# A change to a kernel

A Trainium2 kernel in Tile for eight cores. Each change is traced through the code before it is run; then its result is given, and at the end why.

## The inputs

From the reference program:

~~~python
D_MODEL = 2048
BATCH = 1
SEQ = 512
DEPTH = 1
GRID_W = 64
CTX_LEN = 256
CHUNK = 128
ROWS_PER_CHUNK = CHUNK // GRID_W
MIX_W = D_MODEL
A_WIDTH = MIX_W // 2
A_HEADS = 8
A_HEAD_DIM = A_WIDTH // A_HEADS
B_WIDTH = MIX_W - A_WIDTH
B_HEADS = 4
B_DV = B_WIDTH // B_HEADS
B_DK = B_DV // 2
B_KEY_W = B_HEADS * B_DK
GATE_RANK = 16
GATE_TAU = 16.0
FFN_HIDDEN = -(-8 * D_MODEL // (3 * 256)) * 256
P_IN = 2 * A_WIDTH + 2 * B_KEY_W + 2 * B_WIDTH + 2 * GATE_RANK
EPS = 1e-6
kernel_name = 'hybrid_gmlp_gla_prefix_dit'
_drawn_inputs = setup_float32
def setup_float32(seed: int = 0) -> dict:
    key = jax.random.key(0)
    ks = iter(jax.random.split(key, 32))
    f32 = jnp.float32
    def nrm(shape, scale=1.0):
        return jax.random.normal(next(ks), shape, f32) * scale
    def gain(shape):
        return 1.0 + nrm(shape, 0.05)
    L = DEPTH
    return {
        'x': nrm((BATCH, SEQ, D_MODEL)),
        'c': nrm((BATCH, D_MODEL)),
        'ctx': nrm((BATCH, CTX_LEN, D_MODEL)),
        'c_ctx': nrm((D_MODEL,)),
        'w_mod': nrm((L, D_MODEL, 6 * D_MODEL), 0.5 * D_MODEL ** -0.5),
        'b_mod': nrm((L, 6 * D_MODEL), 0.01),
        'g_pre_mix': gain((L, D_MODEL)),
        'g_post_mix': gain((L, D_MODEL)),
        'g_pre_ffn': gain((L, D_MODEL)),
        'g_post_ffn': gain((L, D_MODEL)),
        'w_in': nrm((L, D_MODEL, P_IN), D_MODEL ** -0.5),
        'gmlp_ln_g': gain((L, A_WIDTH)),
        'gmlp_ln_b': nrm((L, A_WIDTH), 0.01),
        'gmlp_ws': nrm((L, A_HEADS, CHUNK, CHUNK), CHUNK ** -0.5),
        'gmlp_bs': gain((L, A_HEADS, CHUNK)),
        'gla_wd2_fwd': nrm((L, GATE_RANK, B_KEY_W), GATE_RANK ** -0.5),
        'gla_bd_fwd': nrm((L, B_KEY_W), 0.1),
        'gla_wd2_bwd': nrm((L, GATE_RANK, B_KEY_W), GATE_RANK ** -0.5),
        'gla_bd_bwd': nrm((L, B_KEY_W), 0.1),
        'gla_out_g': gain((L, B_WIDTH)),
        'w_out': nrm((L, MIX_W, D_MODEL), MIX_W ** -0.5),
        'w_ffn_in': nrm((L, D_MODEL, 2 * FFN_HIDDEN), D_MODEL ** -0.5),
        'w_ffn_out': nrm((L, FFN_HIDDEN, D_MODEL), FFN_HIDDEN ** -0.5),
    }
def setup_float32(seed=0):
    import zlib
    import numpy as np
    out = dict(_drawn_inputs(seed))
    spreads = {}
    factors = {'ctx': 2.773,
     'c_ctx': 4.233,
     'b_mod': 3.519,
     'g_post_mix': 3.499,
     'g_pre_ffn': 2.853,
     'g_post_ffn': 3.79,
     'gmlp_ln_g': 6.208,
     'gmlp_ln_b': 64.0,
     'gmlp_bs': 6.447,
     'gla_wd2_fwd': 3.473,
     'gla_bd_fwd': 8.0,
     'gla_wd2_bwd': 2.837,
     'gla_bd_bwd': 8.0,
     'gla_out_g': 6.951}
    for name, (base, spread) in spreads.items():
        noise = np.random.default_rng([zlib.crc32(name.encode()), seed]).standard_normal(out[name].shape)
        drawn = base * np.exp(spread * noise) if base else spread * noise
        out[name] = __import__('jax').numpy.asarray(drawn.astype(out[name].dtype))
    for name, factor in factors.items():
        out[name] = (out[name] * factor).astype(out[name].dtype)
    return out
def setup_inputs():
    return {k: jnp.asarray(v).astype(jnp.bfloat16) for k, v in setup_float32(0).items()}
~~~

## The kernel

This version passes the check below.

~~~python
import numpy as np
import concourse.bass as bass
from concourse import mybir
BF = mybir.dt.bfloat16
F32 = mybir.dt.float32
AF = mybir.ActivationFunctionType
OP = mybir.AluOpType
ORDERED = {mybir.EngineType.Activation, mybir.EngineType.SP, mybir.EngineType.Pool, mybir.EngineType.PE}
RG = [list(range(8))]
D = 2048
KT = 16
EPS = 1e-6
CLAMP = 38.0
HID = 704
DBG = {}
def input_shard_spec():
    return {"w_ffn_out": (None, ("core_a", "core_b", "hbm"), None)}
def _decay_tables():
    t = np.arange(128)
    tabs = np.zeros((128, 2, 640), np.float32)
    for d in range(2):
        def span(lo, hi):
            return ((t >= lo) & (t < hi)).astype(np.float32)
        for i in range(128):
            if d == 0:
                a = span(i + 1, 64) if i < 64 else span(64, i + 1)
                s = (i // 64) * 64
                b = span(i + 1, s + 32) if i < s + 32 else span(s + 32, i + 1)
                iq, ik = span(0, i + 1), span(i + 1, 128)
                m = (i // 32) * 32 + 16
                dd = span(m, i + 1) if i >= m else -span(i + 1, m)
            else:
                a = span(64, i) if i >= 64 else span(i, 64)
                s = (i // 64) * 64
                b = span(s + 32, i) if i >= s + 32 else span(i, s + 32)
                iq, ik = span(i, 128), span(0, i)
                m = (i // 32) * 32 + 16
                dd = span(i, m) if i < m else -span(m, i)
            tabs[:, d, i] = a
            tabs[:, d, 128 + i] = b
            tabs[:, d, 256 + i] = iq
            tabs[:, d, 384 + i] = ik
            tabs[:, d, 512 + i] = dd
    return tabs / 16.0
def _consts():
    ident = np.eye(128, dtype=np.float32)
    j = np.arange(128)[:, None]
    i = np.arange(128)[None, :]
    maskf = (j <= i).astype(np.float32)
    maskb = (j >= i).astype(np.float32)
    sel = np.zeros((128, 8, 128), np.float32)
    for R in range(8):
        for a in range(16):
            for g in range(8):
                sel[16 * R + a, g, 8 * a + g] = 1.0
    tot = np.full((128, 1), 1.0 / 16.0, np.float32)
    pad = np.zeros((128, 1), np.float32)
    rep = np.zeros((128, 128), np.float32)
    e5 = np.zeros((128, 128), np.float32)
    for p in range(32):
        rep[p, np.arange(128) % 32 == p] = 1.0
    for m in range(4):
        e5[m, 32 * m:32 * m + 32] = 1.0
    e5[4, 64:96] = 1.0
    return np.concatenate(
        [ident, rep, e5, _decay_tables().reshape(128, -1), tot, pad,
         maskf, maskb, sel.reshape(128, -1)], axis=1)
C_ID, C_REP, C_E5, C_TAB = 0, 128, 256, 384
C_TOT = C_TAB + 1280
C_MF = C_TOT + 2
C_SEL = C_MF + 256
C_W = C_SEL + 1024
class Mem:
    def __init__(self, pool):
        self.pool, self.n = pool, 0
    def at(self, off, shape, dt, name):
        return self.pool.tile(list(shape), dt, name=name, tag=name, offset=off)
def kernel(tc, ins, outs):
    import ml_dtypes
    nc = tc.nc
    out = outs[0]
    bf = ml_dtypes.bfloat16
    ctab = nc.inline_tensor(_consts().astype(bf), name="ctab")
    gm = np.zeros((128, 256), np.float32)
    for p in range(128):
        gm[p, 0:128][np.arange(128) // 8 == p // 8] = 1.0
    for p in range(8):
        gm[p, 128:256][np.arange(128) % 8 == p] = 1.0
    gtab = nc.inline_tensor(gm, name="gtab")
    ps_tab = np.zeros((8, 8, 128), np.float32)
    for r in range(8):
        ps_tab[r, [2 * (r // 2), 2 * (r // 2) + 1], :] = 1.0
    pstab = nc.inline_tensor(ps_tab.astype(bf), name="pstab")
    pid = nc.sync.partition_id()
    dma = nc.sync.dma_start
    with tc.sbuf_pool(name="small", bufs=1) as sm, tc.sbuf_pool(name="big", bufs=1) as bigp, \
            tc.psum_pool(name="psum", bufs=8) as pp, tc.manual_schedule(engines=ORDERED):
        def ps(shape, dt=F32):
            return pp.tile(list(shape), dt, name="ps", tag="ps")
        def t(shape, dt, name, bufs=None):
            if bufs:
                return sm.tile(list(shape), dt, name=name, tag=name, bufs=bufs)
            return sm.tile(list(shape), dt, name=name, tag=name)
        big = Mem(bigp)
        mm = nc.tensor.matmul
        R1 = 0
        R2 = R1 + 22528
        R3 = R2 + 22528
        R4 = R3 + 24576
        R5 = R4 + 32768
        R6 = R5 + 40960
        R7 = R6 + 16384
        wm2 = big.at(R4, [128, 4, KT, 256], BF, "wm2")
        xT = big.at(R3, [128, KT, 768], BF, "xT")
        win = big.at(R2, [128, KT, 544], BF, "win")
        wug = big.at(R7, [128, KT, 256], BF, "wug")
        wm1 = [[big.at(R5 + 8192 * kh + 4096 * m, [128, 8, 256], BF, "wm1%d%d" % (kh, m)) for m in range(2)] for kh in range(2)]
        xg = [big.at(R5 + 16384 + 6144 * q, [128, 8, 4, 96], BF, "xg%d" % q) for q in range(4)]
        xown = big.at(R1, [96, D], BF, "xown")
        junk = big.at(R1 + 4096, [96, 1024], BF, "junk")
        junk2 = big.at(R1 + 6144, [96, 1024], BF, "junk2")
        azs = [big.at(R1 + 8192 + 2048 * i, [128, 2, 256], F32, "az%d" % i) for i in range(3)]
        dT = big.at(R1 + 14336, [128, 768], BF, "dT")
        xsb = [big.at(R1 + 15872 + 768 * q, [128, 4, 96], BF, "xsb%d" % q) for q in range(4)]
        cst = t([128, C_W], BF, "cst")
        gcst = t([128, 256], F32, "gcst")
        gmat, rep8 = gcst[:, 0:128], gcst[0:8, 128:256]
        rows = t([40, 128], BF, "rows")
        rowb = t([8, 128], BF, "rowb")
        ident = cst[:, C_ID:C_ID + 128]
        tabs = cst[:, C_TAB:C_TAB + 1280].rearrange("p (d m) -> p d m", d=2)
        wmod = ins["w_mod"]
        bmod = ins["b_mod"]
        xd, cd = ins["x"], ins["ctx"]
        wi = ins["w_in"]
        W_D, W_K, W_VV, W_V, W_Q = 0, 32, 160, 288, 416
        def ldw(dst0, n, src, parts=1):
            kn = KT // parts
            for p in range(parts):
                dma(out=win[:, kn * p:kn * p + kn, dst0:dst0 + n], in_=wi[0, 128 * kn * p:128 * kn * (p + 1), src].rearrange("(k p) c -> p k c", p=128))
        def ldm(kh, m):
            dma(out=wm1[kh][m][:], in_=wmod[0, 1024 * kh:1024 * kh + 1024, bass.ds(pid * 256 + 2048 * m, 256)].rearrange("(k p) c -> p k c", p=128))
        dma(out=xown[0:64, :], in_=xd[0, bass.ds(pid * 64, 64), :])
        dma(out=xown[64:96, :], in_=cd[0, bass.ds(pid * 32, 32), :])
        dma(out=rows[0:16, :], in_=ins["c"][0, :].rearrange("(k p) -> k p", p=128))
        dma(out=rows[16:32, :], in_=ins["c_ctx"][:].rearrange("(k p) -> k p", p=128))
        dma(out=cst[:, 0:384], in_=ctab[:, 0:384])
        ldm(0, 0)
        ldm(0, 1)
        for m in (0, 1):
            dma(out=rowb[2 * m:2 * m + 2, :], in_=bmod[0, bass.ds(pid * 256 + 2048 * m, 256)].rearrange("(h p) -> h p", p=128))
        dma(out=rowb[4:6, :], in_=ins["g_pre_mix"][0, bass.ds(pid * 256, 256)].rearrange("(h p) -> h p", p=128))
        dma(out=rowb[6:7, :], in_=ins["gla_out_g"][:, bass.ds(pid * 128, 128)])
        dma(out=rowb[7:8, :], in_=ins["gmlp_ln_g"][:, bass.ds(pid * 128, 128)])
        ldm(1, 0)
        ldm(1, 1)
        ldw(W_D, 32, slice(5120, 5152))
        wd2s = t([32, 256], BF, "wd2s")
        nc.vector.memset(wd2s[:], 0.0)
        dma(out=wd2s[0:16, 0:128], in_=ins["gla_wd2_fwd"][0, :, bass.ds((pid // 2) * 128, 128)])
        dma(out=wd2s[16:32, 128:256], in_=ins["gla_wd2_bwd"][0, :, bass.ds((pid // 2) * 128, 128)])
        bd = t([1, 256], BF, "bd")
        dma(out=bd[:, 0:128], in_=ins["gla_bd_fwd"][:, bass.ds((pid // 2) * 128, 128)])
        dma(out=bd[:, 128:256], in_=ins["gla_bd_bwd"][:, bass.ds((pid // 2) * 128, 128)])
        ws = t([128, 128], BF, "ws")
        lbrow = t([1, 128], BF, "lbrow")
        bs = t([1, 128], BF, "bs")
        psel = t([8, 128], BF, "psel")
        b2r = t([5, 256], BF, "b2r")
        nc.vector.memset(b2r[:], 1.0)
        g4r = t([4, 256], BF, "g4r")
        nc.vector.memset(g4r[:], 1.0)
        xres = t([128, 4, 256], BF, "xres")
        wout = t([128, 2, D], BF, "wout")
        modT = t([128, 8, 8], F32, "modT")
        mpar = t([128, 4, 256], F32, "mpar")
        ssall = t([8, 512], BF, "ssall")
        eps_t = t([128, 1], F32, "eps_t")
        nc.vector.memset(eps_t[:], EPS)
        half_t = t([128, 4], F32, "half_t")
        nc.vector.memset(half_t[:], -0.5)
        ones_t = t([128, 128], BF, "ones_t")
        nc.vector.memset(ones_t[:], 1.0)
        ones = ones_t[:]
        def rsqrt(dst, src, n=1):
            nc.gpsimd.tensor_tensor(out=dst, in0=src, in1=half_t[0:src.shape[0], 0:n], op=OP.pow)
        c1 = tc.collective(replica_groups=RG, shared_outs=[modT[:], mpar[:], ssall[:]] + [q[:] for q in xg], sems=7)
        cc = c1.__enter__()
        s_mod, s_mp, s_ss = cc.sems[0:3]
        s_x = cc.sems[3:7]
        lnexp = lambda: nc.scalar.preload_act_table_set("natural_log_exp_and_others")
        lnexp()
        ss = t([96, 2], F32, "ss")
        nc.scalar.activation(junk[:], xown[:, 0:1024], AF.Square, accum_out=ss[:, 0:1])
        nc.vector.tensor_tensor_reduce(out=junk2[:], in0=xown[:, 1024:2048], in1=xown[:, 1024:2048], scale=1.0, scalar=0.0, op0=OP.mult, op1=OP.add, accum_out=ss[:, 1:2])
        ms = t([96, 1], F32, "ms")
        nc.vector.tensor_tensor(out=ms[:], in0=ss[:, 0:1], in1=ss[:, 1:2], op=OP.add)
        rs = t([96, 1], F32, "rs")
        nc.scalar.activation(rs[:], ms[:], AF.Ln, scale=1.0 / D, bias=eps_t[0:96, :])
        nc.scalar.activation(rs[:], rs[:], AF.Exp, scale=-0.5)
        diag = t([96, 96], BF, "diag")
        nc.vector.tensor_scalar(out=diag[:], in0=ident[0:96, 0:96], scalar1=rs[:], scalar2=None, op0=OP.mult)
        qA = [big.at(R6 + 512 * d, [128, 4, 64], BF, "qA%d" % d) for d in range(2)]
        qB = [big.at(R6 + 1024 + 512 * d, [128, 4, 2, 32], BF, "qB%d" % d) for d in range(2)]
        kA = [big.at(R6 + 2048 + 1024 * d, [128, 4, 128], BF, "kA%d" % d) for d in range(2)]
        kB = [big.at(R6 + 4096 + 2048 * d, [128, 4, 2, 128], BF, "kB%d" % d) for d in range(2)]
        kD = [big.at(R6 + 8192 + 4096 * d, [128, 4, 4, 128], BF, "kD%d" % d) for d in range(2)]
        pcr = ps([128, 32], BF)
        nc.tensor.transpose(pcr[:], rows[0:32, :], ident[0:32, 0:32])
        cs = t([128, 2, KT], BF, "cs")
        nc.scalar.activation(cs[:].rearrange("p c k -> p (c k)"), pcr[:], AF.Silu)
        lnexp()
        crep = t([128, KT, 32], BF, "crep")
        xch = []
        for q in range(4):
            px = ps([128, 4, 96])
            for k in range(4):
                mm(px[:, k, :], lhsT=xown[:, 128 * (4 * q + k):128 * (4 * q + k) + 128], rhs=diag[:], start=True, stop=True)
            if q % 2 == 0:
                nc.vector.tensor_copy(xsb[q][:], px[:])
            else:
                nc.scalar.copy(xsb[q][:], px[:])
        def send_x(q):
            inc = cc.remote_dma_broadcast_einops(xg[q][:].rearrange("p r k c -> p r (k c)"), xsb[q][:].rearrange("p k c -> p (k c)"), remote_sem=s_x[q], repeat="R p f -> S p R f")
            cc.wait_inc(s_x[q], inc, acquire=[xg[q][:]])
        send_x(0)
        send_x(1)
        prb = ps([128, 8], BF)
        nc.tensor.transpose(prb[:], rowb[:], ident[0:8, 0:8])
        colb = t([128, 8], F32, "colb")
        nc.vector.tensor_copy(colb[:], prb[:])
        pm = [[ps([128, 2]) for h in range(2)] for m in range(2)]
        for kh in range(2):
            for m in (0, 1):
                for h in range(2):
                    for k in range(8):
                        mm(pm[m][h][:], lhsT=wm1[kh][m][:, k, 128 * h:128 * h + 128], rhs=cs[:, :, 8 * kh + k], start=(kh == 0 and k == 0), stop=(kh == 1 and k == 7))
        msend = t([128, 2, 2, 2], F32, "msend")
        b1 = t([128, 2], F32, "b1")
        nc.vector.tensor_scalar(out=b1[:], in0=colb[:, 2:4], scalar1=1.0, scalar2=None, op0=OP.add)
        for h in range(2):
            nc.vector.tensor_scalar(out=msend[:, h, 1, :], in0=pm[0][h][:], scalar1=colb[:, h:h + 1], scalar2=None, op0=OP.add)
            nc.vector.tensor_scalar(out=msend[:, h, 0, :], in0=pm[1][h][:], scalar1=b1[:, h:h + 1], scalar2=colb[:, 4 + h:5 + h], op0=OP.add, op1=OP.mult)
        inc = cc.remote_dma_broadcast_einops(modT[:], msend[:].rearrange("p h s c -> p (h s c)"), remote_sem=s_mod, repeat="R p f -> S p R f")
        cc.wait_inc(s_mod, inc, acquire=[modT[:]])
        send_x(2)
        send_x(3)
        nc.gpsimd.memset(win[0:1, 0, W_K:W_K + 1], 0.0)
        ldw(W_K, 128, bass.ds((pid // 2) * 128 + 2560, 128), 2)
        ldw(W_Q, 128, bass.ds((pid // 2) * 128 + 2048, 128))
        dma(out=cst[:, 384:C_SEL], in_=ctab[:, 384:C_SEL])
        ldw(W_VV, 128, bass.ds(pid * 128 + 3072, 128))
        ldw(W_V, 128, bass.ds(pid * 128 + 1024, 128))
        dma(out=wug[:, :, 0:128], in_=wi[0, :, bass.ds(pid * 128, 128)].rearrange("(k p) c -> p k c", p=128))
        dma(out=wug[:, :, 128:256], in_=wi[0, :, bass.ds(pid * 128 + 4096, 128)].rearrange("(k p) c -> p k c", p=128))
        dma(out=ws[:], in_=ins["gmlp_ws"][0, bass.ds(pid, 1), :, :].rearrange("o i j -> (o i) j"))
        dma(out=lbrow[:], in_=ins["gmlp_ln_b"][:, bass.ds(pid * 128, 128)])
        dma(out=bs[:], in_=ins["gmlp_bs"][0, bass.ds(pid, 1), :])
        dma(out=psel[:], in_=pstab[bass.ds(pid, 1), :, :].rearrange("o a b -> (o a) b"))
        dma(out=gcst[:], in_=gtab[:, :])
        dma(out=cst[:, C_SEL:C_W], in_=ctab[:, C_SEL:C_W])
        dma(out=b2r[0:4, :], in_=bmod[0, 4096:12288].rearrange("(m c) -> m c", c=2048)[:, bass.ds(pid * 256, 256)])
        for m, nm in ((0, "g_post_mix"), (2, "g_pre_ffn"), (3, "g_post_ffn")):
            dma(out=g4r[m:m + 1, :], in_=ins[nm][:, bass.ds(pid * 256, 256)])
        dma(out=xres[:], in_=xd[0].rearrange("(t r a) (g c) -> r (a g) t c", t=4, r=8, g=8)[bass.ds(pid, 1)].rearrange("o p t c -> (o p) t c"))
        for m in range(4):
            dma(out=wm2[:, m, :, :], in_=wmod[0, :, bass.ds(pid * 256 + 2048 * (m + 2), 256)].rearrange("(k p) c -> p k c", p=128))
        dma(out=wout[:, 0, :], in_=ins["w_out"][0, bass.ds(pid * 128, 128), :])
        dma(out=wout[:, 1, :], in_=ins["w_out"][0, bass.ds(pid * 128 + 1024, 128), :])
        for d in range(2):
            for z in (kA, kB, kD):
                nc.gpsimd.memset(z[d][:], 0.0)
        nc.gpsimd.tensor_copy(crep[:], cs[:, 0, :].unsqueeze(2).to_broadcast([128, KT, 32]))
        wd2 = t([128, 256], BF, "wd2")
        pwd = ps([128, 256])
        mm(pwd[:], lhsT=cst[0:32, C_REP:C_REP + 128], rhs=wd2s[:], start=True, stop=True)
        nc.scalar.copy(wd2[:], pwd[:])
        for k in range(KT):
            R, h = k // 2, k % 2
            src = xg[k // 4][:, :, k % 4, :]
            for (c0, c1_, w, s0, s1) in ((0, 256, 1, 64, 96), (256, 768, 0, 0, 64)):
                dst = xT[:, k, c0:c1_].rearrange("p (r c) -> p r c", r=8)
                sc, sh = modT[:, R, 4 * h + w:4 * h + w + 1], modT[:, R, 4 * h + 2 + w:4 * h + 3 + w]
                if w == 0:
                    nc.vector.tensor_scalar(out=dst, in0=src[:, :, s0:s1], scalar1=sc, scalar2=sh, op0=OP.mult, op1=OP.add)
                else:
                    nc.scalar.activation(dst, src[:, :, s0:s1], AF.Identity, scale=sc, bias=sh)
        pdx, pdc = ps([128, 512]), ps([128, 256])
        for kk in range(4):
            for (pd, c0, c1_) in ((pdx, 256, 768), (pdc, 0, 256)):
                for g4 in range(4):
                    k = 4 * kk + g4
                    mm(pd[32 * g4:32 * g4 + 32, :], lhsT=win[:, k, W_D:W_D + 32], rhs=xT[:, k, c0:c1_], start=(kk == 0), stop=(kk == 3), tile_position=(0, 32 * g4))
        nc.scalar.copy(dT[:, 0:256], pdc[:])
        nc.vector.tensor_copy(dT[:, 256:768], pdx[:])
        GOFF = R5
        E1 = [big.at(GOFF + 4096 * d, [128, 4, 4, 128], BF, "E1%d" % d) for d in range(2)]
        EDq = [big.at(GOFF + 8192 + 1024 * d, [128, 4, 128], BF, "EDq%d" % d) for d in range(2)]
        EDk = [big.at(GOFF + 10240 + 1024 * d, [128, 4, 128], BF, "EDk%d" % d) for d in range(2)]
        qD = [big.at(GOFF + 12288 + 1024 * d, [128, 4, 128], BF, "qD%d" % d) for d in range(2)]
        qI = [big.at(GOFF + 14336 + 1024 * d, [128, 4, 128], BF, "qI%d" % d) for d in range(2)]
        kI = [big.at(GOFF + 16384 + 1536 * d, [128, 6, 128], BF, "kI%d" % d) for d in range(2)]
        kIN = [big.at(GOFF + 19456 + 1536 * d, [128, 6, 128], BF, "kIN%d" % d) for d in range(2)]
        scS = [big.at(GOFF + 22528 + 1024 * d, [128, 4, 128], BF, "scS%d" % d) for d in range(2)]
        Sf = [[big.at(GOFF + 28672 + 2048 * d + 512 * n, [128, 128], F32, "Sf%d%d" % (d, n)) for n in range(4)] for d in range(2)]
        Sb = [big.at(GOFF + 25600 + 1024 * d, [128, 4, 128], BF, "Sb%d" % d) for d in range(2)]
        Sc = [big.at(GOFF + 24576 + 512 * d, [128, 128], F32, "Sc%d" % d) for d in range(2)]
        EC = big.at(GOFF + 27648, [128, 2, 2, 128], BF, "EC")
        Dc = [big.at(GOFF + 28672 + 2048 * d, [128, 4, 128], F32, "Dc%d" % d) for d in range(2)]
        la = big.at(GOFF + 32768, [128, 6, 256], BF, "la")
        kT = big.at(GOFF + 35840, [128, 768], BF, "kT")
        vv = big.at(GOFF + 37376, [128, 6, 128], BF, "vv")
        qT = big.at(GOFF + 38912, [128, 512], BF, "qT")
        def proj(w0, c0, c1_):
            p = ps([128, c1_ - c0])
            for k in range(KT):
                mm(p[:], lhsT=win[:, k, w0:w0 + 128], rhs=xT[:, k, c0:c1_], start=(k == 0), stop=(k == KT - 1))
            return p
        pk = proj(W_K, 0, 256)
        nc.vector.tensor_copy(kT[:, 0:256], pk[:])
        for pr in range(3):
            pl = ps([128, 2, 256])
            mm(pl[:], lhsT=ones[0:1, :], rhs=bd[:].unsqueeze(1).to_broadcast([1, 2, 256]), start=True, stop=False)
            for c in range(2):
                n = 2 * pr + c
                mm(pl[:, c, :], lhsT=dT[:, 128 * n:128 * n + 128], rhs=wd2[:], start=False, stop=(c == 1))
            az = azs[pr]
            nc.scalar.activation(az[:], pl[:], AF.Abs)
            nc.scalar.activation(az[:], az[:], AF.Exp, scale=-1.0)
            nc.scalar.activation(az[:], az[:], AF.Ln, bias=1.0)
            nc.vector.scalar_tensor_tensor(out=la[:, 2 * pr:2 * pr + 2, :], in0=pl[:], scalar=0.0, in1=az[:], op0=OP.min, op1=OP.subtract)
        pk = proj(W_K, 256, 768)
        nc.vector.tensor_copy(kT[:, 256:768], pk[:])
        pk = proj(W_Q, 256, 768)
        nc.vector.tensor_scalar(out=qT[:], in0=pk[:], scalar1=128.0 ** -0.5, scalar2=None, op0=OP.mult)
        tot = t([128, 2, 6], F32, "tot")
        kTv = kT[:].rearrange("p (n i) -> p n i", n=6)
        kx = kTv[:, 2:6, :]
        qx = qT[:].rearrange("p (n i) -> p n i", n=4)
        vg = t([128, 4, 128], F32, "vg")
        def mul(o, a, b):
            nc.vector.tensor_tensor(out=o, in0=a, in1=b, op=OP.mult)
        def e1(d, n):
            pe = ps([128, 512])
            mm(pe[:], lhsT=la[:, 2 + n, 128 * d:128 * d + 128], rhs=tabs[:, d, 0:512], start=True, stop=True)
            nc.scalar.activation(E1[d][:, n, :, :].rearrange("p g i -> p (g i)"), pe[:], AF.Exp)
        def ed(d):
            pdd = ps([128, 4, 128])
            for n in range(4):
                mm(pdd[:, n, :], lhsT=la[:, 2 + n, 128 * d:128 * d + 128], rhs=tabs[:, d, 512:640], start=True, stop=True)
            nc.vector.tensor_scalar(out=Dc[d][:], in0=pdd[:], scalar1=CLAMP, scalar2=-CLAMP, op0=OP.min, op1=OP.max)
            nc.scalar.activation(EDq[d][:], Dc[d][:], AF.Exp)
            nc.scalar.activation(EDk[d][:], Dc[d][:], AF.Exp, scale=-1.0)
        def vtile(n):
            pv = ps([128, 256])
            c0 = 256 + 128 * n
            for k in range(KT):
                mm(pv[:], lhsT=xT[:, k, c0:c0 + 128], rhs=win[:, k, W_VV:W_VV + 256], start=(k == 0), stop=(k == KT - 1))
            nc.vector.tensor_copy(vv[:, 2 + n, :], pv[:, 0:128])
            nc.scalar.activation(vg[:, n, :], pv[:, 128:256], AF.Gelu_apprx_tanh)
        def muls(d):
            ql, kl = (64, 0) if d == 0 else (0, 64)
            mul(kI[d][:, 2:6, :], kx, E1[d][:, :, 3, :])
            mul(qI[d][:], qx, E1[d][:, :, 2, :])
            mul(qA[d][:], qx[:, :, ql:ql + 64], E1[d][:, :, 0, ql:ql + 64])
            mul(kA[d][:, :, kl:kl + 64], kx[:, :, kl:kl + 64], E1[d][:, :, 0, kl:kl + 64])
            for b in range(2):
                q0 = 64 * b + (32 if d == 0 else 0)
                k0 = 64 * b + (0 if d == 0 else 32)
                mul(qB[d][:, :, b, :], qx[:, :, q0:q0 + 32], E1[d][:, :, 1, q0:q0 + 32])
                mul(kB[d][:, :, b, k0:k0 + 32], kx[:, :, k0:k0 + 32], E1[d][:, :, 1, k0:k0 + 32])
            mul(qD[d][:], qx, EDq[d][:])
            for b in range(4):
                mul(kD[d][:, :, b, 32 * b:32 * b + 32], kx[:, :, 32 * b:32 * b + 32], EDk[d][:, :, 32 * b:32 * b + 32])
        pt_ = ps([128, 2, 6])
        for d in range(2):
            for n in range(6):
                mm(pt_[:, d, n:n + 1], lhsT=la[:, n, 128 * d:128 * d + 128], rhs=cst[:, C_TOT:C_TOT + 1], start=True, stop=True)
        nc.scalar.activation(tot[:], pt_[:], AF.Exp)
        pc = ps([128, 2, 2, 128])
        for d in range(2):
            for n in range(2):
                mm(pc[:, d, n, :], lhsT=la[:, n, 128 * d:128 * d + 128], rhs=tabs[:, d, 384:512], start=True, stop=True)
        nc.scalar.activation(EC[:], pc[:], AF.Exp)
        for d in range(2):
            mul(kI[d][:, 0:2, :], kTv[:, 0:2, :], EC[:, d, :, :])
        for n in range(4):
            e1(0, n)
        pv = ps([128, 2, 128])
        for n in range(2):
            for k in range(KT):
                mm(pv[:, n, :], lhsT=xT[:, k, 128 * n:128 * n + 128], rhs=win[:, k, W_VV:W_VV + 128], start=(k == 0), stop=(k == KT - 1))
        nc.vector.tensor_copy(vv[:, 0:2, :], pv[:])
        ed(0)
        for n in range(4):
            e1(1, n)
        muls(0)
        vtile(0)
        ed(1)
        vtile(1)
        muls(1)
        def trans(d):
            ptr = ps([128, 8, 128], BF)
            need = [0, 1] + ([2, 3, 4] if d == 0 else [3, 4, 5])
            for n in need:
                nc.tensor.transpose(ptr[:, n, :], kI[d][:, n, :], ident)
            lo, hi = need[2], need[4] + 1
            nc.scalar.copy(kIN[d][:, 0:2, :], ptr[:, 0:2, :])
            nc.scalar.copy(kIN[d][:, lo:hi, :], ptr[:, lo:hi, :])
        def states(d):
            pkc = ps([128, 2, 128])
            for n in range(2):
                mm(pkc[:, n, :], lhsT=kIN[d][:, n, :], rhs=vv[:, n, :], start=True, stop=True)
            pkx = ps([128, 4, 128])
            corder = [0, 1] if d == 0 else [1, 0]
            xorder = [0, 1, 2, 3] if d == 0 else [3, 2, 1, 0]
            for n in xorder[0:3]:
                mm(pkx[:, n, :], lhsT=kIN[d][:, 2 + n, :], rhs=vv[:, 2 + n, :], start=True, stop=True)
            nc.vector.tensor_copy(Sc[d][:], pkc[:, corder[0], :])
            nc.vector.scalar_tensor_tensor(out=Sf[d][xorder[0]][:], in0=Sc[d][:], scalar=tot[:, d, corder[1]:corder[1] + 1], in1=pkc[:, corder[1], :], op0=OP.mult, op1=OP.add)
            for ii, n in enumerate(xorder):
                nc.gpsimd.tensor_copy(Sb[d][:, n, :], Sf[d][n][:])
                if ii < 3:
                    nc.vector.scalar_tensor_tensor(out=Sf[d][xorder[ii + 1]][:], in0=Sf[d][n][:], scalar=tot[:, d, 2 + n:3 + n], in1=pkx[:, n, :], op0=OP.mult, op1=OP.add)
        def scores(d):
            psc = ps([128, 4, 128])
            for n in range(4):
                for b in range(4):
                    mm(psc[:, n, 32 * b:32 * b + 32], lhsT=kD[d][:, n, b, :], rhs=qD[d][:, n, 32 * b:32 * b + 32], start=(n == 0 and b == 0), stop=False)
                for b in range(2):
                    q0 = 64 * b + (32 if d == 0 else 0)
                    mm(psc[:, n, q0:q0 + 32], lhsT=kB[d][:, n, b, :], rhs=qB[d][:, n, b, :], start=False, stop=False)
                ql = 64 if d == 0 else 0
                mm(psc[:, n, ql:ql + 64], lhsT=kA[d][:, n, :], rhs=qA[d][:, n, :], start=False, stop=(n == 3))
            msk = cst[:, C_MF + 128 * d:C_MF + 128 * d + 128].unsqueeze(1).to_broadcast([128, 4, 128])
            nc.vector.tensor_tensor(out=scS[d][:], in0=psc[:], in1=msk, op=OP.mult)
        uT = t([128, 4, 128], BF, "uT")
        gh = t([128, 4, 128], BF, "gh")
        G = t([128, 4, 128], F32, "G")
        def ug(n):
            pug = ps([128, 2, 128])
            c0 = 256 + 128 * n
            for j in range(2):
                for k in range(KT):
                    mm(pug[:, j, :], lhsT=wug[:, k, 128 * j:128 * j + 128], rhs=xT[:, k, c0:c0 + 128], start=(k == 0), stop=(k == KT - 1))
                if j == 0:
                    nc.scalar.activation(uT[:, n, :], pug[:, 0, :], AF.Gelu_apprx_tanh)
            nc.scalar.activation(gh[:, n, :], pug[:, 1, :], AF.Tanh, scale=0.5)
            nc.vector.scalar_tensor_tensor(out=G[:, n, :], in0=gh[:, n, :], scalar=1.0, in1=pug[:, 1, :], op0=OP.add, op1=OP.mult)
        vtile(2)
        trans(0)
        vtile(3)
        trans(1)
        wf = ins["w_ffn_in"]
        wfih = [big.at(r, [128, 8, 2 * HID], BF, "wfi%d" % i) for i, r in enumerate((R1, R2))]
        def ldwfi(c):
            dst = wfih[c // 4][:, 2 * (c % 4):2 * (c % 4) + 2, :]
            for (o, n, so) in ((0, HID, 0), (HID + 64, 640, 8 * HID), (HID, 64, 8 * HID + 640)):
                dma(out=dst[:, :, o:o + n], in_=wf[0, 256 * c:256 * c + 256, bass.ds(pid * HID + so, n)].rearrange("(k p) c -> p k c", p=128))
        def gated_ldwfi(c):
            nc.gpsimd.memset(wfih[c // 4][0:1, 2 * (c % 4):2 * (c % 4) + 2, 0:1], 0.0)
            ldwfi(c)
        for c in range(3):
            ldwfi(c)
        st = t([128, 4, 6], F32, "st")
        mv = t([128, 4, 2], F32, "mv")
        for n in range(4):
            nc.vector.bn_stats(st[:, n, :], vg[:, n, :])
            nc.vector.bn_aggr(mv[:, n, :], st[:, n, :])
        vr = t([128, 4], F32, "vr")
        nc.vector.tensor_scalar(out=vr[:], in0=mv[:, :, 1], scalar1=EPS, scalar2=None, op0=OP.add)
        vr2 = t([128, 4], F32, "vr2")
        rsqrt(vr2[:], vr[:], 4)
        vn = t([128, 4, 128], BF, "vn")
        for n in range(4):
            nc.vector.tensor_scalar(out=vn[:, n, :], in0=vg[:, n, :], scalar1=mv[:, n, 0:1], scalar2=vr2[:, n:n + 1], op0=OP.subtract, op1=OP.mult)
        pw = ps([128, 128], BF)
        nc.tensor.transpose(pw[:], ws[:], ident)
        wsT = t([128, 128], BF, "wsT")
        wsum = t([1, 128], BF, "wsum")
        nc.vector.tensor_copy(wsT[:], pw[:])
        states(0)
        pws = ps([1, 128])
        mm(pws[:], lhsT=ones[:, 0:1], rhs=wsT[:], start=True, stop=True)
        nc.vector.tensor_copy(wsum[:], pws[:])
        scores(0)
        states(1)
        scores(1)
        pb = ps([128, 128])
        mm(pb[:], lhsT=lbrow[:], rhs=wsum[:], start=True, stop=False)
        mm(pb[:], lhsT=ones[0:1, :], rhs=bs[:], start=False, stop=True)
        bsb = t([128, 128], F32, "bsb")
        nc.scalar.copy(bsb[:], pb[:])
        ug(0)
        lnexp()
        po = ps([128, 4, 128])
        for n in range(4):
            for d in range(2):
                mm(po[:, n, :], lhsT=vv[:, 2 + n, :], rhs=scS[d][:, n, :], start=(d == 0), stop=False)
            for d in range(2):
                mm(po[:, n, :], lhsT=Sb[d][:, n, :], rhs=qI[d][:, n, :], start=False, stop=(d == 1))
        sq = big.at(GOFF, [128, 512], BF, "sq")
        nc.scalar.activation(sq[:], po[:].rearrange("p n i -> p (n i)"), AF.Square)
        pss = ps([128, 512])
        mm(pss[:], lhsT=ones, rhs=sq[:], start=True, stop=True)
        ssm = big.at(GOFF + 6144, [1, 512], BF, "ssm")
        nc.vector.tensor_copy(ssm[:], pss[0:1, :])
        inc = cc.remote_dma_broadcast_einops(ssall[:], ssm[:], remote_sem=s_ss, repeat="R p f -> S (R p) f")
        cc.wait_inc(s_ss, inc, acquire=[ssall[:]])
        gated_ldwfi(3)
        pm2 = ps([128, 256])
        mm(pm2[:], lhsT=cst[0:5, C_E5:C_E5 + 128], rhs=b2r[:], start=True, stop=False)
        for k in range(KT):
            for m in range(4):
                mm(pm2[32 * m:32 * m + 32, :], lhsT=crep[:, k, :], rhs=wm2[:, m, k, :], start=False, stop=(k == KT - 1), tile_position=(0, 32 * m))
        pg4 = ps([128, 256])
        mm(pg4[:], lhsT=cst[0:4, C_E5:C_E5 + 128], rhs=g4r[:], start=True, stop=True)
        gsb = t([128, 256], F32, "gsb")
        nc.scalar.copy(gsb[:], pg4[:])
        mrow = t([128, 256], F32, "mrow")
        nc.vector.tensor_tensor(out=mrow[:], in0=pm2[:], in1=gsb[:], op=OP.mult)
        inc = 0
        for m in range(4):
            inc += cc.remote_dma_broadcast_einops(mpar[:, m, :], mrow[32 * m:32 * m + 16, :], remote_sem=s_mp, repeat="R a f -> S (a R) f")
        cc.wait_inc(s_mp, inc, acquire=[mpar[:]])
        gated_ldwfi(4)
        P1, S2, A2, P3 = [mpar[:, m, :] for m in range(4)]
        a1 = t([128, 2, 128], F32, "a1")
        aT = t([128, 4, 128], BF, "aT")
        bT = t([128, 4, 128], BF, "bT")
        oR = big.at(GOFF + 1024, [128, 4, 128], F32, "oR")
        outgh = t([128, 1], F32, "outgh")
        nc.vector.tensor_scalar(out=outgh[:], in0=colb[:, 6:7], scalar1=0.5, scalar2=None, op0=OP.mult)
        psr = ps([128, 512])
        mm(psr[:], lhsT=psel[:], rhs=ssall[:], start=True, stop=True)
        rb = big.at(GOFF + 3072, [128, 512], F32, "rb")
        nc.scalar.activation(rb[:], psr[:], AF.Ln, scale=1.0 / 256.0, bias=eps_t[:])
        nc.scalar.activation(rb[:], rb[:], AF.Exp, scale=-0.5)
        nc.scalar.preload_act_table(AF.Gelu_apprx_tanh)
        nc.vector.scalar_tensor_tensor(out=oR[:].rearrange("p n i -> p (n i)"), in0=po[:].rearrange("p n i -> p (n i)"), scalar=outgh[:], in1=rb[:], op0=OP.mult, op1=OP.mult)
        def gate(n):
            pa = ps([128, 128])
            mm(pa[:], lhsT=vn[:, n, :], rhs=wsT[:], start=True, stop=True)
            nc.vector.scalar_tensor_tensor(out=a1[:, n % 2, :], in0=pa[:], scalar=colb[:, 7:8], in1=bsb[:], op0=OP.mult, op1=OP.add)
            nc.vector.tensor_tensor(out=aT[:, n, :], in0=a1[:, n % 2, :], in1=uT[:, n, :], op=OP.mult)
            nc.vector.tensor_tensor(out=bT[:, n, :], in0=oR[:, n, :], in1=G[:, n, :], op=OP.mult)
        gate(0)
        ug(1)
        ry = [big.at(R5 + 16384 + 4096 * i, [128, D], BF, "ry%d" % i) for i in range(4)]
        yp = [big.at(R4 + 4096 * i, [128, D], BF, "yp%d" % i) for i in range(4)]
        hall = [big.at(R4 + 16384 + 4096 * i, [128, 8, 256], BF, "hall%d" % i) for i in range(4)]
        x1 = big.at(R6, [128, 4, 256], F32, "x1")
        N0 = R6 + 4096
        zs = [big.at(N0 + 1024 * i, [128, 256], F32, "z%d" % i) for i in range(2)]
        h1s = [big.at(N0 + 2048 + 1024 * i, [128, 256], F32, "h1%d" % i) for i in range(2)]
        hbs = [big.at(N0 + 4096 + 512 * i, [128, 256], BF, "hb%d" % i) for i in range(2)]
        hss = [big.at(N0 + 5120 + 512 * i, [128, 256], BF, "hs%d" % i) for i in range(4)]
        sls = [big.at(N0 + 7168 + 512 * i, [128, 128], F32, "sl%d" % i) for i in range(3)]
        def reduce_rows(src):
            pr = ps([128, 256])
            for g in range(8):
                mm(pr[:], lhsT=cst[:, C_SEL + 128 * g:C_SEL + 128 * g + 128], rhs=src[:, 256 * g:256 * g + 256], start=(g == 0), stop=(g == 7))
            return pr
        def row_ss(src, nm):
            j = t([128, 256], BF, "nj", bufs=2)
            s = t([128, 1], F32, nm + "s", bufs=4)
            nc.scalar.activation(j[:], src, AF.Square, accum_out=s[:])
            return s
        def row_rstd(s, nm, pool):
            pst = ps([128, 1])
            mm(pst[:], lhsT=gmat, rhs=s[:], start=True, stop=True)
            r_ = t([128, 1], F32, nm + "r", bufs=4)
            if pool:
                m_ = t([128, 1], F32, nm + "m", bufs=4)
                nc.vector.tensor_scalar(out=m_[:], in0=pst[:], scalar1=1.0 / D, scalar2=EPS, op0=OP.mult, op1=OP.add)
                rsqrt(r_[:], m_[:])
            else:
                nc.scalar.activation(r_[:], pst[:], AF.Ln, scale=1.0 / D, bias=eps_t[:])
                nc.scalar.activation(r_[:], r_[:], AF.Exp, scale=-0.5)
            return r_
        def run_skewed(gens, starts):
            step, live = 0, set(range(len(gens)))
            while live:
                for i in sorted(live):
                    if step >= starts[i]:
                        try:
                            next(gens[i])
                        except StopIteration:
                            live.discard(i)
                step += 1
        def wout_tile(tt, cc, sem):
            for nb in range(4):
                py = ps([128, 512])
                mm(py[:], lhsT=aT[:, tt, :], rhs=wout[:, 0, 512 * nb:512 * nb + 512], start=True, stop=False)
                mm(py[:], lhsT=bT[:, tt, :], rhs=wout[:, 1, 512 * nb:512 * nb + 512], start=False, stop=True)
                dst = yp[tt][:, 512 * nb:512 * nb + 512]
                if nb == 0:
                    nc.vector.tensor_copy(dst, py[:])
                else:
                    nc.scalar.copy(dst, py[:])
                if nb == 1:
                    yield
            inc = cc.remote_dma_broadcast_einops(ry[tt][:], yp[tt][:], remote_sem=sem, rearrange="R (S a) f -> S (R a) f")
            cc.wait_inc(sem, inc, acquire=[ry[tt][:]])
            if tt < 3:
                gated_ldwfi(5 + tt)
            yield
        def y_chain(tt, cc, sem):
            pr = reduce_rows(ry[tt])
            s1 = row_ss(pr[:], "n1")
            yield
            r1 = row_rstd(s1, "n1", True)
            z = zs[tt % 2]
            nc.vector.scalar_tensor_tensor(out=z[:], in0=pr[:], scalar=r1[:], in1=P1, op0=OP.mult, op1=OP.mult)
            nc.vector.tensor_tensor(out=x1[:, tt, :], in0=z[:], in1=xres[:, tt, :], op=OP.add)
            s2 = row_ss(x1[:, tt, :], "n2")
            yield
            r2 = row_rstd(s2, "n2", True)
            h1 = h1s[tt % 2]
            nc.vector.scalar_tensor_tensor(out=h1[:], in0=x1[:, tt, :], scalar=r2[:], in1=A2, op0=OP.mult, op1=OP.mult)
            hb = hbs[tt % 2]
            nc.vector.tensor_tensor(out=hb[:], in0=h1[:], in1=S2, op=OP.add)
            yield
            ph = ps([128, 2, 128], BF)
            for h in range(2):
                nc.tensor.transpose(ph[:, h, :], hb[:, 128 * h:128 * h + 128], ident)
            hs = hss[tt]
            nc.vector.tensor_copy(hs[:].rearrange("p (h g a) -> p h g a", h=2, g=8), ph[:].rearrange("p h (a g) -> p h g a", g=8))
            inc = cc.remote_dma_broadcast_einops(hall[tt][:], hs[:], remote_sem=sem, repeat="R p f -> S p R f")
            cc.wait_inc(sem, inc, acquire=[hall[tt][:]])
            yield
        wfo = big.at(R5, [128, 6, D], BF, "wfo")
        hid = big.at(R5 + 24576 + 8192, [128, 6, 512], BF, "hid")
        def ffn_in_tile(tt):
            def hmul(pq, off):
                for k in range(KT):
                    g, h = k // 2, k % 2
                    mm(pq, lhsT=wfih[k // 8][:, k % 8, off:off + 128], rhs=hall[tt][:, :, 128 * h + 16 * g:128 * h + 16 * g + 16], start=(k == 0), stop=(k == KT - 1))
            cols = slice(128 * tt, 128 * tt + 128)
            for i in range(5):
                pab = ps([128, 2, 128])
                hmul(pab[:, 0, :], 128 * i)
                yield
                hmul(pab[:, 1, :], HID + 64 + 128 * i)
                sl = sls[i % 3]
                nc.scalar.activation(sl[:], pab[:, 0, :], AF.Silu)
                nc.vector.tensor_tensor(out=hid[:, i, cols], in0=sl[:], in1=pab[:, 1, :], op=OP.mult)
                yield
            pab = ps([128, 128])
            hmul(pab[:], 640)
            sl = sls[2]
            nc.scalar.activation(sl[64:128, :], pab[0:64, :], AF.Silu)
            nc.vector.tensor_tensor(out=hid[64:128, 5, cols], in0=sl[64:128, :], in1=pab[64:128, :], op=OP.mult)
            yield
        def steps(g, n=100):
            for _ in range(n):
                if next(g, "end") == "end":
                    return
        c1.__exit__(None, None, None)
        with tc.collective(replica_groups=RG, shared_outs=[r[:] for r in ry] + [h[:] for h in hall], sems=8) as cc:
            s_y, s_h = cc.sems[0:4], cc.sems[4:8]
            W = [wout_tile(tt, cc, s_y[tt]) for tt in range(4)]
            C = [y_chain(tt, cc, s_h[tt]) for tt in range(4)]
            F = [ffn_in_tile(tt) for tt in range(4)]
            steps(W[0])
            gate(1)
            steps(W[1])
            ug(2)
            next(C[0])
            gate(2)
            next(W[2])
            next(C[0])
            steps(W[2])
            next(C[1])
            ug(3)
            nc.scalar.preload_act_table(AF.Silu)
            next(C[0])
            next(C[1])
            next(C[2])
            next(C[0])
            gate(3)
            next(W[3])
            next(C[1])
            next(C[2])
            steps(W[3])
            steps(F[0], 1)
            next(C[1])
            next(C[2])
            steps(F[0], 2)
            next(C[3])
            next(C[2])
            steps(F[0], 1)
            next(C[3])
            steps(F[0], 2)
            next(C[3])
            steps(F[0], 2)
            next(C[3])
            nc.gpsimd.memset(wfo[0:1, :, 0:1], 0.0)
            nc.gpsimd.memset(wfo[0:64, 5, :], 0.0)
            nc.gpsimd.memset(hid[0:64, 5, :], 0.0)
            for k in range(5):
                dma(out=wfo[:, k, :], in_=ins["w_ffn_out"][0, 128 * k:128 * k + 128, :])
            dma(out=wfo[64:128, 5, :], in_=ins["w_ffn_out"][0, 640:704, :])
            for tt in range(4):
                steps(F[tt])
        lnexp()
        rf = [big.at(R4 + 4096 * i, [128, D], BF, "rf%d" % i) for i in range(4)]
        fp = [big.at(R3 + 4096 * i, [128, D], BF, "fp%d" % i) for i in range(4)]
        ofin = [big.at(R1 + 4096 * i, [128, 8, 256], BF, "ofin%d" % i) for i in range(4)]
        z3s = [big.at(N0 + 1024 * i, [128, 256], F32, "z3%d" % i) for i in range(2)]
        obs = [big.at(N0 + 2048 + 512 * i, [128, 256], BF, "ob%d" % i) for i in range(4)]
        def ffn_out_tile(tt, cc, sems):
            for nb in range(4):
                py = ps([128, 512])
                for k in range(6):
                    mm(py[:], lhsT=hid[:, k, 128 * tt:128 * tt + 128], rhs=wfo[:, k, 512 * nb:512 * nb + 512], start=(k == 0), stop=(k == 5))
                dst = fp[tt][:, 512 * nb:512 * nb + 512]
                if nb % 2 == 0:
                    nc.vector.tensor_copy(dst, py[:])
                else:
                    nc.scalar.copy(dst, py[:])
                if len(sems) == 4:
                    inc = cc.remote_dma_broadcast_einops(rf[tt][:, 512 * nb:512 * nb + 512], dst, remote_sem=sems[nb], rearrange="R (S a) f -> S (R a) f")
                    cc.wait_inc(sems[nb], inc, acquire=[rf[tt][:, 512 * nb:512 * nb + 512]])
                elif nb == 3:
                    inc = cc.remote_dma_broadcast_einops(rf[tt][:], fp[tt][:], remote_sem=sems[0], rearrange="R (S a) f -> S (R a) f")
                    cc.wait_inc(sems[0], inc, acquire=[rf[tt][:]])
                yield
        def f_chain(tt, cc, sem):
            pr = reduce_rows(rf[tt])
            s3 = row_ss(pr[:], "n3")
            yield
            r3 = row_rstd(s3, "n3", False)
            yield
            z = z3s[tt % 2]
            nc.vector.scalar_tensor_tensor(out=z[:], in0=pr[:], scalar=r3[:], in1=P3, op0=OP.mult, op1=OP.mult)
            ob = obs[tt]
            nc.vector.tensor_tensor(out=ob[:], in0=z[:], in1=x1[:, tt, :], op=OP.add)
            inc = cc.remote_dma_broadcast_einops(ofin[tt][:], ob[:], remote_sem=sem, repeat="R p f -> S p R f")
            cc.wait_inc(sem, inc, acquire=[ofin[tt][:]])
            yield
            dma(out=out[0, 128 * tt:128 * tt + 128, :].rearrange("(r a) (g c) -> (a g) r c", a=16, g=8), in_=ofin[tt][:])
            yield
        with tc.collective(replica_groups=RG, shared_outs=[r[:] for r in rf] + [o[:] for o in ofin], sems=11) as cc:
            s_f, s_o = cc.sems[0:7], cc.sems[7:11]
            run_skewed([ffn_out_tile(tt, cc, s_f[tt:tt + 1] if tt < 3 else s_f[3:7]) for tt in range(4)] + [f_chain(tt, cc, s_o[tt]) for tt in range(4)],
                       [0, 4, 8, 12, 6, 10, 14, 16])
~~~

## The check

Each version is built for the chip and then run in the instruction-level simulator with its race detector on. The run must end, and the outputs must be finite and agree with the reference within bounds. A version can fail by a data race, a semaphore race, a deadlock, NaN or inf, wrong values, a read of memory that it has not written, or a refusal by the build. The simulator fills memory that was never written with NaN and refuses most reads of bytes that still belong to an earlier tile. Tile gives a tile its slot at its first write; tiles of one tag take their slots in the order in which the code first writes them, while other ready work may be reordered; a deadlock over slots is found when the kernel is built. The race detector takes semaphore waits and drains, with what follows from them, as order. Queue order serves between TensorE's matmuls and transposes, except in the row-tile case below; on another engine it does not order a compute instruction's write after an earlier compute instruction's read, whatever the distance. It also counts as data races, when nothing orders them, two engines on one PSUM bank and 32-partition quadrant, reads included; two matmuls from different row tiles of one tiling mode into one bank and quadrant; and two Pool instructions in which different Q7 cores both read or both write the same 16 partitions, the cores being counted from each operand's start partition. A wait on an engine's compute instruction covers its earlier compute instructions. Most reads of SBUF or PSUM bytes last written under another tensor's name are refused, padding included.

## Change 1, to the kernel above

~~~diff
--- before.py
+++ after.py
@@ -399,6 +399,10 @@
         ed(1)
         vtile(1)
         muls(1)
+        pg4 = ps([128, 256])
+        mm(pg4[:], lhsT=cst[0:4, C_E5:C_E5 + 128], rhs=g4r[:], start=True, stop=True)
+        gsb = t([128, 256], F32, "gsb")
+        nc.scalar.copy(gsb[:], pg4[:])
         def trans(d):
             ptr = ps([128, 8, 128], BF)
             need = [0, 1] + ([2, 3, 4] if d == 0 else [3, 4, 5])
@@ -438,15 +442,23 @@
         gh = t([128, 4, 128], BF, "gh")
         G = t([128, 4, 128], F32, "G")
         def ug(n):
-            pug = ps([128, 2, 128])
             c0 = 256 + 128 * n
-            for j in range(2):
+            def proj_t(j):
+                p = ps([128, 128])
                 for k in range(KT):
-                    mm(pug[:, j, :], lhsT=wug[:, k, 128 * j:128 * j + 128], rhs=xT[:, k, c0:c0 + 128], start=(k == 0), stop=(k == KT - 1))
-                if j == 0:
-                    nc.scalar.activation(uT[:, n, :], pug[:, 0, :], AF.Gelu_apprx_tanh)
-            nc.scalar.activation(gh[:, n, :], pug[:, 1, :], AF.Tanh, scale=0.5)
-            nc.vector.scalar_tensor_tensor(out=G[:, n, :], in0=gh[:, n, :], scalar=1.0, in1=pug[:, 1, :], op0=OP.add, op1=OP.mult)
+                    mm(p[:], lhsT=wug[:, k, 128 * j:128 * j + 128], rhs=xT[:, k, c0:c0 + 128], start=(k == 0), stop=(k == KT - 1))
+                return p
+            p = proj_t(0)
+            nc.scalar.activation(uT[:, n, :], p[:], AF.Gelu_apprx_tanh)
+            yield
+            p = proj_t(1)
+            nc.scalar.activation(gh[:, n, :], p[:], AF.Tanh, scale=0.5)
+            nc.vector.scalar_tensor_tensor(out=G[:, n, :], in0=gh[:, n, :], scalar=1.0, in1=p[:], op0=OP.add, op1=OP.mult)
+            yield
+        def steps(g, n=100):
+            for _ in range(n):
+                if next(g, "end") == "end":
+                    return
         vtile(2)
         trans(0)
         vtile(3)
@@ -462,6 +474,18 @@
             ldwfi(c)
         for c in range(3):
             ldwfi(c)
+        pw = ps([128, 128], BF)
+        nc.tensor.transpose(pw[:], ws[:], ident)
+        wsT = t([128, 128], BF, "wsT")
+        wsum = t([1, 128], BF, "wsum")
+        nc.vector.tensor_copy(wsT[:], pw[:])
+        states(0)
+        pws = ps([1, 128])
+        mm(pws[:], lhsT=ones[:, 0:1], rhs=wsT[:], start=True, stop=True)
+        nc.vector.tensor_copy(wsum[:], pws[:])
+        scores(0)
+        states(1)
+        scores(1)
         st = t([128, 4, 6], F32, "st")
         mv = t([128, 4, 2], F32, "mv")
         for n in range(4):
@@ -474,25 +498,18 @@
         vn = t([128, 4, 128], BF, "vn")
         for n in range(4):
             nc.vector.tensor_scalar(out=vn[:, n, :], in0=vg[:, n, :], scalar1=mv[:, n, 0:1], scalar2=vr2[:, n:n + 1], op0=OP.subtract, op1=OP.mult)
-        pw = ps([128, 128], BF)
-        nc.tensor.transpose(pw[:], ws[:], ident)
-        wsT = t([128, 128], BF, "wsT")
-        wsum = t([1, 128], BF, "wsum")
-        nc.vector.tensor_copy(wsT[:], pw[:])
-        states(0)
-        pws = ps([1, 128])
-        mm(pws[:], lhsT=ones[:, 0:1], rhs=wsT[:], start=True, stop=True)
-        nc.vector.tensor_copy(wsum[:], pws[:])
-        scores(0)
-        states(1)
-        scores(1)
         pb = ps([128, 128])
         mm(pb[:], lhsT=lbrow[:], rhs=wsum[:], start=True, stop=False)
         mm(pb[:], lhsT=ones[0:1, :], rhs=bs[:], start=False, stop=True)
         bsb = t([128, 128], F32, "bsb")
         nc.scalar.copy(bsb[:], pb[:])
-        ug(0)
+        steps(ug(0))
         lnexp()
+        pa = ps([128, 4, 128])
+        for n in range(4):
+            mm(pa[:, n, :], lhsT=vn[:, n, :], rhs=wsT[:], start=True, stop=True)
+        a1 = vg
+        nc.vector.scalar_tensor_tensor(out=a1[:], in0=pa[:], scalar=colb[:, 7:8], in1=bsb[:].unsqueeze(1).to_broadcast([128, 4, 128]), op0=OP.mult, op1=OP.add)
         po = ps([128, 4, 128])
         for n in range(4):
             for d in range(2):
@@ -513,10 +530,6 @@
         for k in range(KT):
             for m in range(4):
                 mm(pm2[32 * m:32 * m + 32, :], lhsT=crep[:, k, :], rhs=wm2[:, m, k, :], start=False, stop=(k == KT - 1), tile_position=(0, 32 * m))
-        pg4 = ps([128, 256])
-        mm(pg4[:], lhsT=cst[0:4, C_E5:C_E5 + 128], rhs=g4r[:], start=True, stop=True)
-        gsb = t([128, 256], F32, "gsb")
-        nc.scalar.copy(gsb[:], pg4[:])
         mrow = t([128, 256], F32, "mrow")
         nc.vector.tensor_tensor(out=mrow[:], in0=pm2[:], in1=gsb[:], op=OP.mult)
         inc = 0
@@ -525,7 +538,6 @@
         cc.wait_inc(s_mp, inc, acquire=[mpar[:]])
         gated_ldwfi(4)
         P1, S2, A2, P3 = [mpar[:, m, :] for m in range(4)]
-        a1 = t([128, 2, 128], F32, "a1")
         aT = t([128, 4, 128], BF, "aT")
         bT = t([128, 4, 128], BF, "bT")
         oR = big.at(GOFF + 1024, [128, 4, 128], F32, "oR")
@@ -539,13 +551,11 @@
         nc.scalar.preload_act_table(AF.Gelu_apprx_tanh)
         nc.vector.scalar_tensor_tensor(out=oR[:].rearrange("p n i -> p (n i)"), in0=po[:].rearrange("p n i -> p (n i)"), scalar=outgh[:], in1=rb[:], op0=OP.mult, op1=OP.mult)
         def gate(n):
-            pa = ps([128, 128])
-            mm(pa[:], lhsT=vn[:, n, :], rhs=wsT[:], start=True, stop=True)
-            nc.vector.scalar_tensor_tensor(out=a1[:, n % 2, :], in0=pa[:], scalar=colb[:, 7:8], in1=bsb[:], op0=OP.mult, op1=OP.add)
-            nc.vector.tensor_tensor(out=aT[:, n, :], in0=a1[:, n % 2, :], in1=uT[:, n, :], op=OP.mult)
+            nc.vector.tensor_tensor(out=aT[:, n, :], in0=a1[:, n, :], in1=uT[:, n, :], op=OP.mult)
             nc.vector.tensor_tensor(out=bT[:, n, :], in0=oR[:, n, :], in1=G[:, n, :], op=OP.mult)
         gate(0)
-        ug(1)
+        steps(ug(1))
+        gate(1)
         ry = [big.at(R5 + 16384 + 4096 * i, [128, D], BF, "ry%d" % i) for i in range(4)]
         yp = [big.at(R4 + 4096 * i, [128, D], BF, "yp%d" % i) for i in range(4)]
         hall = [big.at(R4 + 16384 + 4096 * i, [128, 8, 256], BF, "hall%d" % i) for i in range(4)]
@@ -652,38 +662,33 @@
             nc.scalar.activation(sl[64:128, :], pab[0:64, :], AF.Silu)
             nc.vector.tensor_tensor(out=hid[64:128, 5, cols], in0=sl[64:128, :], in1=pab[64:128, :], op=OP.mult)
             yield
-        def steps(g, n=100):
-            for _ in range(n):
-                if next(g, "end") == "end":
-                    return
         c1.__exit__(None, None, None)
         with tc.collective(replica_groups=RG, shared_outs=[r[:] for r in ry] + [h[:] for h in hall], sems=8) as cc:
             s_y, s_h = cc.sems[0:4], cc.sems[4:8]
             W = [wout_tile(tt, cc, s_y[tt]) for tt in range(4)]
             C = [y_chain(tt, cc, s_h[tt]) for tt in range(4)]
             F = [ffn_in_tile(tt) for tt in range(4)]
+            u2, u3 = ug(2), ug(3)
             steps(W[0])
-            gate(1)
+            steps(u2)
+            gate(2)
             steps(W[1])
-            ug(2)
             next(C[0])
-            gate(2)
+            next(u3)
+            next(C[0])
+            steps(u3)
+            nc.scalar.preload_act_table(AF.Silu)
+            gate(3)
             next(W[2])
+            next(C[1])
             next(C[0])
             steps(W[2])
             next(C[1])
-            ug(3)
-            nc.scalar.preload_act_table(AF.Silu)
+            next(W[3])
             next(C[0])
+            steps(W[3])
             next(C[1])
             next(C[2])
-            next(C[0])
-            gate(3)
-            next(W[3])
-            next(C[1])
-            next(C[2])
-            steps(W[3])
-            steps(F[0], 1)
             next(C[1])
             next(C[2])
             steps(F[0], 2)
@@ -691,6 +696,7 @@
             next(C[2])
             steps(F[0], 1)
             next(C[3])
+            next(C[2])
             steps(F[0], 2)
             next(C[3])
             steps(F[0], 2)
~~~

### Trace

**Step 1, the hunks in order.**
- After `muls(1)`: the `pg4` matmul, `gsb` and its ACT copy arrive from after `pm2`. This touches a `ps` slot, `g4r`, `cst`.
- `ug` becomes a generator with two separate `[128, 128]` `ps` tiles instead of one `pug`. `steps` moves up.
- `pw`, `wsT`, `states`, `scores` move ahead of the `bn_stats`/`vn` block. Pool now does the `Sb` copies before `rsqrt`.
- `steps(ug(0))`; a four-tile `pa` and one `scalar_tensor_tensor` into `a1 = vg`.
- The old `pg4`/`gsb` and the old `a1` tile disappear.
- `gate(n)` loses its matmul; `gate(1)` moves up behind `steps(ug(1))`.
- The second collective's sequence of `W`, `C`, `u2`, `u3`, `F[0]` is rearranged.

**Step 2, `pg4` early.** Are all rows of `g4r` written? `nc.vector.memset(g4r[:], 1.0)` fills four rows, and DMAs overwrite rows 0, 2, 3. `cst[0:4, C_E5...]` lies in columns 256 to 383, loaded by `ctab[:, 0:384]`. The `g4r` DMAs stand on SP before `xres` and `wm2`, and none of the loads before them waits for anything after `muls(1)`. The reader is one ACT copy, so the slot returns at once. `gsb` keeps its tag and size, and `mrow` reads it later under the same name.

**Step 3, the new `ug`.** Does every call get driven? A bare `ug(n)` would emit nothing. The calls are `steps(ug(0))`, `steps(ug(1))`, `steps(u2)`, and `next(u3)` followed by `steps(u3)`. `steps` is now defined before `vtile(2)`, ahead of its first use. Each half writes its own bank: p0 is read by ACT alone. p1 is read by ACT (`gh`) and then by DVE (`G`), and `G` takes `gh` as `in0`, so the two PSUM reads of that bank are ordered by data. The old form had PE writing the second half of a bank beside an ACT read of the first; that pairing is gone. `wug` at R7 and `xT` at R3 must survive until `u3`: R7 gets no later tile, and `fp` at R3 is first written in the third collective.

**Step 4, moved `states`/`scores`.** Does anything in them need `vn` or `vr2`? `states` uses `kIN`, `vv`, `tot`; `scores` uses `kD`, `qD`, `kB`, `qB`, `kA`, `qA`, `cst`. None does. On Pool, eight `Sb` copies now precede `rsqrt(vr2)`. They need `Sf`, which comes from DVE and PE work on the states. PE reaches both `states` calls before any instruction that waits on `vn`. So there is no cycle PE to Pool to PE. The Pool operands all start at partition 0 and span 128, so each core stays on its own partitions.

**Step 5, `pa` and `a1 = vg`.** Four matmuls with `start=True` go into one bank at disjoint columns 0, 128, 256, 384, 2 KiB in total. The Trainium skill's PSUM page says `first_mm` clears bits and not data; each group is a single matmul, so nothing that must accumulate is lost. The DVE instruction has `in0` in PSUM and `in1=bsb` broadcast in SBUF: one PSUM tensor input, legal; `colb[:, 7:8]` is a per-partition fp32 scalar.

Does the write into `vg` race with earlier reads? The readers are `bn_stats` and the four `vn` writers on DVE. Each `vn[:, n, :]` feeds a matmul of `pa`, and `a1` waits for all four, so each `vn` read has completed; `bn_stats` feeds `vr2`, which feeds `vn`. The data chain itself orders it. No later line wants the old `vg`. The type is F32 `[128, 4, 128]`, the same as needed, with the same values as before: `pa*colb + bsb`. `bsb` is written by ACT before.

**Step 6, PSUM slots around `po`.** Could eight banks run out? In PE order: p0, p1, `pa`, `po`, `pss`, `pm2`, `psr`, p0, p1 of `ug(1)`. `po` stays live until `oR`, which waits for `psr` and `rb`. Only three allocations lie between `po` and that read, and `pss` and `pm2` are drained by reads that need no later PE work. At most four are held at once.

**Step 7, gates against their data.** `gate(0)` follows `ug(0)`, `a1`, `oR`. `gate(1)` follows `steps(ug(1))`. In the collective: `W[0]`, `u2`, `gate(2)`, `W[1]`, C0, `u3` half, C0, `u3` end, Silu preload, `gate(3)`, then `W[2]`. `aT`/`bT` 2 and 3 are therefore written before `W[2]` and `W[3]` read them. No Gelu follows the Silu preload, and C uses only `Square` on ACT.

**Step 8, generator counts.** `y_chain` has four yields, and `hall[tt]` is sent in the fourth.
- C0: after `W[1]`; between the `u3` halves; after C1's first; after `next(W[3])`. Four.
- C1: after `next(W[2])`; after `steps(W[2])`; after `steps(W[3])`; once more. Four.
- C2: two before `steps(F[0], 2)`, one after C3's first, and the added `next(C[2])`. Four.
- C3: after F 2, after F 1, after F 2, after F 2. Four.

Each C first step follows the matching `W` send: C1.1 comes after `W[1]`, C2.1 after `steps(W[2])`, C3.1 after `steps(W[3])`. F[0] takes 2+1+2+2 = 7 steps instead of 8, and the loop over `steps(F[tt])` finishes it. Its first step follows C0.4, and `ldwfi` 5 to 7 come from W0 to W2, all earlier.

**Step 9, the shared small tiles.** `hbs[0]` is written in C0.3, read in C0.4, and rewritten in C2.3, which comes later. `hbs[1]`: C1.4 precedes C3.3. `zs` and `h1s` are used within one step. Live PSUM: `pr` of one or two chains, `pst`, one `pab`, one `py`: below eight.

**Step 10, waits between cores.** Could a wait hold back a send it needs? All cores run one order. Each `wait_inc` follows its own send, and each send needs only work already placed before it: `W[k]` its gates, C.4 the Pool `rsqrt` of steps 2 and 3. Where `wait_inc` sits is not printed, but with every send preceding its wait in program order, no queue placement closes a cycle. Semaphores stay one per tile (`s_y[tt]`, `s_h[tt]`).

**Step 11, region reuse.** `wfo` at R5 to R5+24576 covers `oR`, last read by `gate(3)`, and `ry[0]`, `ry[1]`, read in C0.1 and C1.1; its first memset follows C3.4. `hid[:, 0]` is written by `F[0]` over `la`, whose readers ended before `po`. The Pool memset of `hid[0:64, 5]` meets no earlier write, since seven steps reach only i = 3.

**Step 12, weighing.** No fault was found. The riskiest new access is the write of `a1` over `vg`, closed by `mm(pa[:, n, :], lhsT=vn[:, n, :], ...)`, which makes the write depend on every reader. The remaining doubt is the builder's slot scheduling under the new order. The forecast is a pass.

Verdict before the run: it passes the check (chance of passing: 87 in 100).

### Result

The version passed the check.

## Why change 1 passed

A near version was refused by the build:

~~~text
ValueError: Not enough space for pool "big" with 164 kb per partition, max_allocated=0 in MemoryType.SB. There was 163.78125 kb per partition left
Pool allocated at kernel.py:96
~~~

From that version to this one:

~~~diff
--- before.py
+++ after.py
@@ -509,5 +509,5 @@
         for n in range(4):
             mm(pa[:, n, :], lhsT=vn[:, n, :], rhs=wsT[:], start=True, stop=True)
-        a1 = t([128, 4, 128], F32, "a1")
+        a1 = vg
         nc.vector.scalar_tensor_tensor(out=a1[:], in0=pa[:], scalar=colb[:, 7:8], in1=bsb[:].unsqueeze(1).to_broadcast([128, 4, 128]), op0=OP.mult, op1=OP.add)
         po = ps([128, 4, 128])
~~~

It most easily breaks at `a1`. `gate` no longer computes its own product, so all four tiles of `a1` must live at once: `[128, 4, 128]` F32 is 2048 bytes per partition, where the removed `[128, 2, 128]` tile took 1024.

The near version gave that a new tile, `a1 = t([128, 4, 128], F32, "a1")`. Its build stopped: pool "big" needs 164 kb (R7 at 159744 plus `wug`'s 8192 is 167936 bytes) and 163.78125 kb was left, 0.21875 kb or 224 bytes short. The two versions differ only in that line. `a1 = vg` adds no storage, so by count 165.78125 kb is left. The deciding rule, that both pools must fit the partition, comes from the message and the offsets.

The reuse is safe through data, as the code shows. Each `vn[:, n, :]` reads `vg` and feeds `mm(pa[:, n, :], lhsT=vn[:, n, :], ...)`. The write into `a1` reads all of `pa`, so it waits for the matmuls and hence for every `vn` read. The `bn_stats` reads precede `vn` through `mv` and `vr2`. `vg` has the shape and dtype needed, no later line wants its old contents, and `gate` reads the bytes under the same tile.

On a chip. No chip run of this version is shown, and a pass in the simulator leaves that open.

The trace in hindsight. The forecast was right. Step 5 decided it: it closed the overwrite of `vg` through the matmuls that read `vn`. It weighed the reuse by order, type and dead contents; no step formed the space sum that the near version's message turns on.

Step 6 is false in "At most four are held at once": if DVE lags, `p1`, `pa`, `po`, `pss` and `pm2` can all be unread, which is five. That is still under eight, so its conclusion stands. Step 9's list of live PSUM tiles leaves out `ph` and the `p` of `u3`; in the order of the code the count still stays below eight.

Step 10 left a point open, "Where `wait_inc` sits is not printed". The settled fact is that by default it executes nothing and holds no engine; later accesses to the `acquire` buffers wait.

The result settles the doubt about slot scheduling in step 12.

To carry over. When a change merges per-tile work into one wider result in a nearly full SBUF, add up the pool bytes. If a dead tile is reused to save them, check that the overwriting instruction is ordered after every earlier reader of that tile, whether by data, as here, or by a wait or drain.
